# A change to a kernel

A Trainium2 kernel in raw Bass. Each change is traced through the code before it is run; then its result is given, and at the end why.

## The inputs

From the reference program:

~~~python
D_MODEL = 1024
BATCH = 1
SEQ = 256
DEPTH = 1
HEAD_DIM = 64
N_HEADS_MOBA = 8
N_HEADS_FOX = 8
MOBA_WIDTH = N_HEADS_MOBA * HEAD_DIM
FOX_WIDTH = N_HEADS_FOX * HEAD_DIM
MIX_WIDTH = MOBA_WIDTH + FOX_WIDTH
IN_WIDTH = 3 * MOBA_WIDTH + 3 * FOX_WIDTH + N_HEADS_FOX
MOBA_BLOCK = 256
MOBA_TOPK = 3
MOBA_QCHUNK = 64
FOX_QBLOCK = 128
N_BUCKETS = 32
MAX_DISTANCE = 128
N_MEM = 256
XATTN_HEADS = 4
XATTN_HEAD_DIM = D_MODEL // XATTN_HEADS
PEER_HEADS = 8
PEER_NKEYS = 128
PEER_N_EXPERTS = PEER_NKEYS * PEER_NKEYS
PEER_TOPK = 16
PEER_DKEY = 128
PEER_TOKEN_CHUNK = 128
EPS = 1e-6
NEG_INF = -1e30
kernel_name = "hymba_moba_fox_peer_layer"
_drawn_inputs = setup_inputs
def setup_inputs(seed: int = 0) -> dict:
    key = jax.random.key(seed)
    ks = jax.random.split(key, 24)
    nrm = lambda k, shape, s: jax.random.normal(k, shape, jnp.float32) * s
    gain = lambda k, shape: 1.0 + 0.01 * jax.random.normal(k, shape, jnp.float32)
    L = DEPTH
    return {
        "x": nrm(ks[0], (BATCH, SEQ, D_MODEL), 1.0),
        "mem": nrm(ks[1], (BATCH, N_MEM, D_MODEL), 1.0),
        "norm_mix": gain(ks[2], (L, D_MODEL)),
        "w_in": nrm(ks[3], (L, D_MODEL, IN_WIDTH), D_MODEL ** -0.5),
        "b_forget": 2.0 + 0.1 * jax.random.normal(ks[4], (L, N_HEADS_FOX), jnp.float32),
        "rel_bias": nrm(ks[5], (N_BUCKETS, N_HEADS_MOBA), 0.5),
        "g_moba_out": gain(ks[6], (L, MOBA_WIDTH)),
        "g_fox_out": gain(ks[7], (L, FOX_WIDTH)),
        "w_out": nrm(ks[8], (L, MIX_WIDTH, D_MODEL), MIX_WIDTH ** -0.5),
        "norm_xattn": gain(ks[9], (L, D_MODEL)),
        "norm_mem": gain(ks[10], (L, D_MODEL)),
        "w_xq": nrm(ks[11], (L, D_MODEL, D_MODEL), D_MODEL ** -0.5),
        "w_xk": nrm(ks[12], (L, D_MODEL, D_MODEL), D_MODEL ** -0.5),
        "w_xv": nrm(ks[13], (L, D_MODEL, D_MODEL), D_MODEL ** -0.5),
        "w_xo": nrm(ks[14], (L, D_MODEL, D_MODEL), D_MODEL ** -0.5),
        "norm_ffn": gain(ks[15], (L, D_MODEL)),
        "w_peer_query": nrm(ks[16], (L, D_MODEL, PEER_HEADS * PEER_DKEY), D_MODEL ** -0.5),
        "peer_subkeys_1": nrm(ks[17], (L, PEER_HEADS, PEER_NKEYS, PEER_DKEY // 2), (PEER_DKEY // 2) ** -0.5),
        "peer_subkeys_2": nrm(ks[18], (L, PEER_HEADS, PEER_NKEYS, PEER_DKEY // 2), (PEER_DKEY // 2) ** -0.5),
        "peer_expert_down": nrm(ks[19], (L, PEER_N_EXPERTS, D_MODEL), D_MODEL ** -0.5),
        "peer_expert_up": nrm(ks[20], (L, PEER_N_EXPERTS, D_MODEL), PEER_HEADS ** -0.5),
        "norm_final": gain(ks[21], (D_MODEL,)),
    }
def setup_inputs(seed=0):
    import zlib
    import numpy as np
    out = dict(_drawn_inputs(seed))
    spreads = {}
    factors = {'norm_mix': 3.129,
     'g_moba_out': 5.164,
     'g_fox_out': 5.415,
     'norm_xattn': 8.0,
     'norm_mem': 8.0,
     'norm_ffn': 35.944,
     'norm_final': 30.019}
    for name, (base, spread) in spreads.items():
        noise = np.random.default_rng([zlib.crc32(name.encode()), seed]).standard_normal(out[name].shape)
        drawn = base * np.exp(spread * noise) if base else spread * noise
        out[name] = __import__('jax').numpy.asarray(drawn.astype(out[name].dtype))
    for name, factor in factors.items():
        out[name] = (out[name] * factor).astype(out[name].dtype)
    return out
~~~

## The kernel

This version passes the check below. Parts that the changes do not touch are left out, as marked.

~~~python
import math
from contextlib import ExitStack
import numpy as np
import concourse.bass as bass
from concourse import mybir
P = 128
D = 1024
SEQ = 256
T = SEQ // P
M = 256
KC = D // P
HD = 64
NH = 8
BLK = 512
XH_N, XHD = 4, 256
PH, PK = 8, 16
NKEY = 128
N_BUCKETS, MAX_DISTANCE = 32, 128
EPS = 1e-6
NEG = -1e30
W_SLOTS = 6
HC = BLK // 2
NS = 6
NB = 4
LAG = 4
SPT = PH * PK
FDIST = 384
# ... lines 28 to 41 left out
def hybrid_layer(nc, A, out, bias_scratch):
    f32, i32, u32, f32r = mybir.dt.float32, mybir.dt.int32, mybir.dt.uint32, mybir.dt.float32r
    ALU, ACT, AX = mybir.AluOpType, mybir.ActivationFunctionType, mybir.AxisListType
# ... lines 45 to 49 left out
    BN = {key: n for n, key in enumerate(blocks)}
    halves = [(name, b, i) for name, b in blocks if name in ("w_xk", "w_xv", "w_in") for i in range(2)]
    HN = {key: q for q, key in enumerate(halves)}
    def heads(t, lo, hi):
        out = []
        for h in range(lo, min(lo + 2, hi)):
            out += [("S", t, h)]
        for h in range(lo, hi):
            out += [("PT", t, h)]
            if h + 2 < hi:
                out += [("S", t, h + 2)]
            if h > lo:
                out += [("O", t, h - 1)]
        return out + [("O", t, hi - 1)]
    def xheads(t):
        out = [("xS", t, 0), ("xS", t, 1)]
        for h in range(XH_N):
            out += [("xnorm", t, h), ("xPT", t, h)]
            if h + 2 < XH_N:
                out += [("xS", t, h + 2)]
            if h > 0:
                out += [("xO", t, h - 1)]
        return out + [("xO", t, XH_N - 1)]
    ROOT_AT = 20
    def half_job(q):
        name, b, i = halves[q]
        return {"w_xk": ("mK", b, i), "w_xv": ("mV", b, i), "w_in": ("winv" if i == 0 else "wina", b, i)}[name]
    def projections(lo, hi):
        out = []
        for q in range(lo, hi):
            out += [("split", q + 2, 0)] if q + 2 < len(halves) else []
            out += [half_job(q)]
        return out
    main = [("root_m", 0, 0), ("scale_m", 0, 0), ("root_m", 0, 1), ("scale_m", 0, 1), ("gains", 0, 0),
            ("memT", 0, 0), ("memT", 0, 1), ("memT", 1, 0), ("memT", 1, 1), ("m_parts", 0, 0),
            ("m_parts", 1, 0), ("split", 0, 0), ("split", 1, 0), ("bias", 0, 0), ("root_h", 0, 0), ("root_h", 1, 0),
            ("scale_h", 0, 0), ("scale_h", 1, 0), half_job(0)]
    main += [("hT", t, i) for t in range(T) for i in range(2)] + [("split", 2, 0)] + projections(1, 2)
    main += projections(2, 3) + [("h_parts", 0, 0), ("h_parts", 1, 0), ("f_parts", 0, 0)]
    main += projections(3, 8) + [("forget", 0, 0)]
    main += projections(8, 10) + [("fsum", 0, 0)] + projections(10, len(halves))
    main += heads(0, 0, 2 * NH) + [("o_out", 0, 0), ("o_out", 0, 1), ("o_root", 0, 0), ("o_root", 0, 1)]
    main += [("S", 1, 0), ("S", 1, 1), ("skT", 0, 0), ("skT", 0, 1), ("o_scale", 0, 0)] + heads(1, 0, NH)[2:]
    main += [("oT", 0, 0), ("oT", 0, 1), ("wout", 0, 0), ("wout", 0, 1)]
    fox = heads(1, NH, 2 * NH)
    main += fox[:ROOT_AT] + [("root_x", 0, 0)] + fox[ROOT_AT:ROOT_AT + 6] + [("scale_x", 0, 0)] + fox[ROOT_AT + 6:]
    main += [("o_out", 1, 0), ("o_out", 1, 1), ("o_root", 1, 0), ("o_root", 1, 1)]
    main += [("xT", 0, 0), ("xT", 0, 1), ("xq", 0, 0), ("xq", 0, 1), ("o_scale", 1, 0)]
    xh = xheads(0)
    main += xh[:2] + [("oT", 1, 0), ("oT", 1, 1)] + xh[2:]
    main += [("sqrt_table", 0, 0), ("xo", 0, 0), ("xo", 0, 1), ("root_p", 0, 0), ("wout", 1, 0), ("scale_p", 0, 0),
             ("y_start", 0, 0), ("pT", 0, 0), ("pT", 0, 1), ("start", 0, 0), ("wq_first", 0, 0),
             ("sc_first", 0, 0), ("sc_first", 0, 1), ("top", 0, 0), ("wout", 1, 1), ("wq", 0, 0), ("sc", 0, 0),
             ("sc", 0, 1)]
    slots = [(1, ("wq", 0, 1)), (7, ("sc", 0, 2)), (7, ("sc", 0, 3)),
             (11, ("root_x", 1, 0)), (13, ("scale_x", 1, 0)), (15, ("xT", 1, 0)), (15, ("xT", 1, 1)),
             (21, ("xq", 1, 0)), (27, ("xq", 1, 1))]
    for h in range(XH_N):
        slots += [(35 + 8 * h, ("xS", 1, h)), (41 + 8 * h, ("xnorm", 1, h)), (43 + 8 * h, ("xPT", 1, h)),
                  (49 + 8 * h, ("xO", 1, h))]
    slots += [(79, ("xo", 1, 0)), (85, ("xo", 1, 1)), (89, ("root_p", 1, 0)), (91, ("scale_p", 1, 0)),
              (93, ("pT", 1, 0)), (93, ("pT", 1, 1)), (99, ("wq", 1, 0)), (105, ("sc", 1, 0)), (105, ("sc", 1, 1)),
              (109, ("wq", 1, 1)), (115, ("sc", 1, 2)), (115, ("sc", 1, 3))]
    OWN = ("root_x", "scale_x", "xnorm", "root_p", "scale_p")
    def after_slot(n, products):
        if products:
            own = [(at, i, st) for i, (at, st) in enumerate(slots) if at == n]
        else:
            own = [(at, i, st) for i, (at, st) in enumerate(slots)
                   if (at if st[0] in OWN else at + LAG) == n]
        own.sort(key=lambda e: (e[2][0] in ("xPT",), e[1]))
        return [st for _, _, st in own]
    def block_heads(t, b):
        return range(1 if t == 0 and b == 0 else 4 * b, 4 * b + 4)
    TOP_AT = {3: "keys", 5: "sums", 7: "experts"}
    ordered = main + [st for n in range(SPT) for st in after_slot(n, True)]
    v_jobs = [st for st in ordered if st[0] in ("gains", "memT", "hT", "forget", "skT", "winv", "S", "oT", "wout",
                                                "xT", "xO", "xo", "pT")]
    a_jobs = [st for st in ordered if st[0] in ("bias", "mK", "mV", "wina", "PT", "xS", "xPT", "xq", "wq", "sc",
                                                "wq_first", "sc_first")]
    VN = {key: n for n, key in enumerate(v_jobs)}
    AN = {key: n for n, key in enumerate(a_jobs)}
    ctx = ExitStack()
    with ctx:
        def sb(name, shape, dt=f32):
            return ctx.enter_context(nc.sbuf_tensor(name, shape, dt))
        def pb(name, shape, dt=f32):
            return ctx.enter_context(nc.psum_tensor(name, shape, dt))
        def sem(name):
            return ctx.enter_context(nc.semaphore(name))
        first = ExitStack()
        with first:
            W_r, SPARE_r, QKVB_r, XH_r, SG_r = [
                first.enter_context(nc.sbuf_tensor(name + "_r", shape, f32r))
                for name, shape in (("weights", [P, W_SLOTS, KC * BLK]), ("spare", [P, 4, D]), ("qkvb", [P, 8, D]),
                                    ("x_and_h", [P, T, 2, D]), ("scaled_gffn", [P, 2, D]))]
        W = sb("weights", [P, W_SLOTS, KC * BLK])
        SPARE = sb("spare", [P, 4, D])
        QKVB = sb("qkvb", [P, 8, D])
        XH = sb("x_and_h", [P, T, 2, D])
        SG = sb("scaled_gffn", [P, 2, D])
        Q = QKVB[:, 0:2, :].rearrange("p t (c x) -> p t c x", c=KC)
        K = QKVB[:, 2:4, :].rearrange("p t (c x) -> p t c x", c=KC)
        V = QKVB[:, 4:6, :]
        B = QKVB[:, 6:8, :].rearrange("p a (h x) -> p (a h) x", h=4)
        X = [XH[:, t, 0, :] for t in range(T)]
        HTpage = [XH[:, t, 1, :] for t in range(T)]
        HT = [h.rearrange("p (c x) -> p c x", c=KC) for h in HTpage]
        KM = sb("mem_k", [P, KC, M])
        VM = sb("mem_v", [P, 2, D])
        XS = SG[:, 0, :]
        XQ = XS[:, :].rearrange("p (c x) -> p c x", c=KC)
        gffn = SG[:, 1, :]
        ident = sb("ident", [P, P])
        FM = sb("fox_mask", [P, SEQ])
        Ssb = sb("s_sb", [P, 2, SEQ])
        Pr = sb("probs", [P, 2, SEQ])
        PT = sb("probs_t", [P, 2, SEQ])
# ... lines 168 to 196 left out
        IDX = sb("expert_idx", [P, 3, PK], i32)
        GATE = sb("gates", [P, 3, PK])
# ... lines 199 to 204 left out
        sc = Ssb[:, 1, :].rearrange("p (a x) -> p a x", a=2)
        ROWS = [QKVB[:, 2 * i:2 * i + 2, :].rearrange("p a x -> p (a x)") for i in range(NB)]
        ROWS += [SPARE[:, 2 * i:2 * i + 2, :].rearrange("p a x -> p (a x)") for i in range(NS - NB)]
        wq_early = SPARE[:, :, :].rearrange("p a x -> p (a x)").rearrange("p (k c) -> p k c", k=KC)
        def wslot(name, b):
            return BN[(name, b)] % W_SLOTS
        def wblk(name, b):
            return W[:, wslot(name, b), :].rearrange("p (k c) -> p k c", k=KC)
        SALL = [XH[:, 0, :, :].rearrange("p a x -> p (a x)"), W[:, wslot("w_xq", 1), 0:2 * D]]
        QR = [XS[:, :].rearrange("p (h x) -> p h x", h=PH),
# ... lines 215 to 219 left out
        YS = X
# ... lines 221 to 226 left out
        def half_block(q, of):
            wname, b, half = halves[q]
            return of[:, wslot(wname, b), :].rearrange("p (k c) -> p k c", k=KC)[:, :, half * HC:(half + 1) * HC]
        v_pair, a_pair = pb("v_bank", [P, D]), pb("a_bank", [P, D])
        vb = [v_pair[:, i * BLK:(i + 1) * BLK] for i in range(2)]
        ab = [a_pair[:, i * BLK:(i + 1) * BLK] for i in range(2)]
        y = pb("y", [P, D])
        hp = pb("h_psum", [P, D])
        YP = [y, v_pair]
        HP = [hp, a_pair]
        v_full, v_free = sem("v_full"), sem("v_free")
        a_full, a_free = sem("a_full"), sem("a_free")
        ld_x = [sem(f"ld_x{t}") for t in range(T)]
        ld_early = sem("ld_early")
# ... lines 241 to 261 left out
        w_done, hp_ready, top_ch = sem("w_done"), sem("hp_ready"), sem("top_ch")
# ... lines 263 to 265 left out
        SQ = {key: n + 1 for n, key in enumerate(roots)}
        scales = [st for st in main + [st for _, st in slots]
                  if st[0] in ("scale_m", "scale_h", "o_scale", "scale_x", "scale_p")]
        XN = {key: n + 1 for n, key in enumerate(scales)}
        SN = {key[1:]: n for n, key in enumerate(st for st in main if st[0] == "S")}
        def col(name, t, i):
            return {"root_m": i, "root_h": 2 + t, "o_root": 4 + 2 * t + i, "root_x": 8 + 2 * t,
                    "root_p": 9 + 2 * t, "root_y": 12 + t}[name]
        MEM = [Q[:, m, :, :].rearrange("p c x -> p (c x)") for m in range(2)]
        MEMT = [K[:, m, :, :] for m in range(2)]
        block = ctx.enter_context(nc.Block())
        def load_gain(engine, r):
            name, lo, n = (("norm_mix", 0, 8), ("g_moba_out", 8, 4), ("g_fox_out", 12, 4), ("norm_xattn", 16, 8),
                           ("norm_mem", 24, 8))[r]
            engine.dma_start(grow[lo:lo + n, :], A[name][0].rearrange("(k p) -> k p", p=P)).then_inc(ld_gain, 16)
        @block.sync
        def _(sp):
            def used_up(name, b):
                if name == "w_out":
                    return v_full, VN[("wout", 1, b)] + 1
                return a_full, AN[({"w_xk": "mK", "w_xv": "mV", "w_in": "wina"}[name], b, 1)] + 1
            def load_block(n):
                name, b = blocks[n]
                if n >= W_SLOTS:
                    sp.wait_ge(*used_up(*blocks[n - W_SLOTS]))
                src = A[name][0].rearrange("(k p) c -> p k c", p=P)[:, :, b * BLK:(b + 1) * BLK]
                sp.dma_start(W[:, n % W_SLOTS, :].rearrange("p (k c) -> p k c", k=KC), src)\
                    .then_inc(w_full[n % W_SLOTS], 16)
# ... lines 294 to 307 left out
            for n in range(2, W_SLOTS):
                load_block(n)
            sp.wait_ge(a_free, AN[("bias", 0, 0)] + 1)
            sp.dma_start(bias_scratch, brow.unsqueeze(1).broadcast_to([NH, P, FDIST])).then_inc(brow_out, 16)
            load_block(W_SLOTS)
# ... lines 313 to 317 left out
            for n in range(W_SLOTS + 1, len(blocks)):
                if n == BN[("w_peer_query", 0)]:
                    sp.wait_ge(a_full, AN[("wina", 5, 1)] + 1)
                    sp.wait_ge(v_full, VN[("winv", 5, 0)] + 1)
                    sp.dma_start(wq_early, A["w_peer_query"][0].rearrange("(k p) c -> p k c", p=P)[:, :, 0:BLK])\
                        .then_inc(ld_early, 16)
                    for half, name in enumerate(("peer_subkeys_1", "peer_subkeys_2")):
                        sp.dma_start(sk_nat[:, :, half * HD:(half + 1) * HD], A[name][0].rearrange("h n d -> n h d"))\
                            .then_inc(ld_sk, 16)
                    sp.wait_ge(v_full, VN[("skT", 0, 1)] + 1)
                    sp.dma_start(gffn[:, :], A["norm_ffn"][0:1, :].broadcast_to([P, D])).then_inc(ld_gffn, 16)
                load_block(n)
            sp.wait_ge(v_full, VN[("xo", 1, 0)] + 1)
            sp.dma_start(gfin, A["norm_final"].rearrange("(a d) -> a d", a=1).broadcast_to([P, D]))\
                .then_inc(ld_gfin, 16)
# ... lines 333 to 337 left out
        def _(pool):
            def link(ins, n):
                ins.then_inc(pool_ch, 1)
                pool.wait_ge(pool_ch, n)
# ... lines 342 to 349 left out
            pool.iota(iota16[:], [[1, PK]], base=0, channel_multiplier=0,
                      allow_small_or_imprecise_dtypes=True).then_inc(io_ready, 1)
            for n in range(T * SPT):
                H, k = n // PK, n % PK
                if k == 0:
                    pool.wait_ge(idx_ready, H + 1)
                if n == NB:
                    pool.wait_ge(a_full, AN[("wq", 0, 0)] + 1)
                if n >= NS:
                    pool.wait_ge(up_used, n - NS + 1)
# ... lines 360 to 363 left out
        def _(act):
# ... lines 365 to 369 left out
            def root(key, src, junk, width):
                norm_n[0] += 1
                n = col(*key)
                nc.scalar.activation(junk, src, ACT.Square, accum_out=stat[:, n:n + 1]).then_inc(sum_done, 1)
                act.wait_ge(sum_done, norm_n[0])
                nc.scalar.activation(stat[:, n:n + 1], stat[:, n:n + 1], ACT.Sqrt, bias=eps[:, 0:1],
                                     scale=1.0 / width).then_inc(sq_done, 1)
            def job(key):
                act.wait_ge(a_full, AN[key] + 1)
                return ab[AN[key] % 2]
            def step(name, t, i):
                key = (name, t, i)
                if name == "top":
# ... lines 383 to 401 left out
                elif name == "m_parts":
                    act.wait_ge(v_free, VN[("memT", t, 1)] + 1)
                    act.copy(MH_r[:, t, :], M_whole[:, t, :]).then_inc(mh_ready, 1)
                elif name == "h_parts":
                    act.wait_ge(v_free, VN[("hT", t, 1)] + 1)
                    act.copy(HH_r[:, t, :], H_whole[:, t, :]).then_inc(hh_ready, 1)
                elif name == "split":
# ... lines 409 to 411 left out
                    if t >= 2:
                        used = half_job(t - 2)
                        act.wait_ge(v_full if used[0] == "winv" else a_full,
                                    (VN if used[0] == "winv" else AN)[used] + 1)
                    act.copy(WH_r[t % 2], half_block(t, W)).then_inc(high_ready, 1)
# ... lines 417 to 426 left out
                elif name == "wina":
# ... lines 428 to 431 left out
                    else:
                        dst = (Q if b % 3 == 0 else K)[:, :, (b // 3) * 4 + 2:(b // 3) * 4 + 4, :]
                        act.mul(dst.rearrange("p t c x -> p c t x"),
                                src[:, :].rearrange("p (c t x) -> p c t x", c=2, t=2),
                                HD ** -0.5 if b % 3 == 0 else 1.0).then_inc(a_free, 1)
                elif name == "S":
                    n, nk = SN[(t, i)], (t + 1) * P
                    act.wait_ge(v_free, VN[key] + 1)
                    if n >= 2:
                        prev = [k for k, v in SN.items() if v == n - 2][0]
                        act.wait_ge(a_full, AN[("PT",) + prev] + 1)
                    nc.scalar.activation(Pr[:, n % 2, 0:nk], Ssb[:, n % 2, 0:nk], ACT.Exp,
                                         bias=nmx[:, n % 2:n % 2 + 1], scale=-1.0,
# ... lines 445 to 451 left out
                elif name == "root_x":
                    act.wait_ge(v_free, VN[("wout", t, 1)] + 1)
                    root(key, X[t], XS[:, :], D)
                elif name == "xq":
# ... lines 456 to 467 left out
                elif name == "root_p":
                    act.wait_ge(v_free, VN[("xo", t, 1)] + 1)
                    root(key, X[t], XS[:, :], D)
                elif name in ("wq", "wq_first"):
# ... lines 472 to 486 left out
            def top_softmax(H):
                act.wait_ge(top_in, H + 1)
                nc.scalar.activation(texp[:], tv[:], ACT.Exp, bias=tneg[:, 0:1], accum_out=tsum[:, 0:1])\
                    .then_inc(top_exp, 1)
            def weight(n):
                i, H, k = n % NS, n // PK, n % PK
                act.wait_ge(dot_done, n + 1)
                nc.scalar.activation(gel[:, i:i + 1], dots[:, i:i + 1], ACT.Gelu).then_inc(gelu_done, 1)
                act.wait_ge(gelu_done, n + 1)
                if k == 0:
                    act.wait_ge(gate_ready, H + 1)
                nc.scalar.activation(wgt[:, i:i + 1], gel[:, i:i + 1], ACT.Copy, scale=GATE[:, H % 3, k:k + 1])\
                    .then_inc(w_done, 1)
                act.wait_ge(w_done, n + 1)
                nc.scalar.activation(diag[:, i, :], ident[:, :], ACT.Copy, scale=wgt[:, i:i + 1])\
                    .then_inc(diag_done, 1)
            for st in main:
                step(*st)
            for n in range(T * SPT):
# ... lines 506 to 511 left out
                if n == SPT + NB:
                    act.wait_ge(up_used, SPT)
                    root(("root_y", 0, 0), YP[0][:, :], HTpage[0], D)
            nc.scalar.activation(stat[:, 15:16], eps[:, 0:1], ACT.Sqrt)
            act.wait_ge(up_used, T * SPT)
            root(("root_y", 1, 0), YP[1][:, :], HTpage[1], D)
        @block.vector
        def _(dve):
            chain = [0]
            def link(ins):
                ins.then_inc(dve_ch, 1)
                chain[0] += 1
                dve.wait_ge(dve_ch, chain[0])
            def job(key):
                dve.wait_ge(v_full, VN[key] + 1)
                return vb[VN[key] % 2]
            def rstd(key):
                dve.wait_ge(sq_done, SQ[key])
                c = col(*key)
                link(nc.vector.reciprocal(stat[:, c:c + 1], stat[:, c:c + 1]))
                return stat[:, c:c + 1]
            def gained(key, half, dst, c0):
                src = job(key)
                gain = gcol[:, c0 + 4 * half:c0 + 4 * half + 4].unsqueeze(2).broadcast_to([P, 4, P])
                nc.vector.tensor_tensor(dst[:, 4 * half:4 * half + 4, :],
                                        src[:, :].rearrange("p (c x) -> p c x", c=4),
                                        gain, ALU.mult).then_inc(v_free, 1)
            def step(name, t, i):
                key = (name, t, i)
                if name == "start":
                    start_tile(0)
                elif name == "top":
                    dve.wait_ge(io_ready, 1)
                    dve.wait_ge(a_free, AN[("sc_first", 0, 1)] + 1)
                    for part in TOP_AT.values():
                        top_part(part, 0, 0, static_scores(0))
                if name == "gains":
                    src = job(key)
                    nc.vector.tensor_copy(gcol[:, :], src[:, 0:32]).then_inc(v_free, 1)
                    dve.wait_ge(v_free, VN[key] + 1)
                elif name == "scale_m":
                    r = rstd(("root_m", 0, i))
                    nc.vector.tensor_scalar(MEM[i], MEM[i], r, None, ALU.mult).then_inc(xs_done, 1)
                elif name == "scale_h":
                    r = rstd(("root_h", t, 0))
                    nc.vector.tensor_scalar(V[:, t, :], X[t], r, None, ALU.mult).then_inc(xs_done, 1)
                elif name == "memT":
                    gained(key, i, MEMT[t], 24)
# ... lines 560 to 577 left out
                elif name == "skT":
                    src = job(key)
                    nc.vector.tensor_copy(skT[:, 4 * i:4 * i + 4, :], src[:, :].rearrange("p (c x) -> p c x", c=4))\
                        .then_inc(v_free, 1)
                elif name == "forget":
                    src = job(key)
                    nc.vector.tensor_scalar(small[:, 0, :], src[0:NH, 0:SEQ], bf[:, 0:1], None, ALU.add)\
                        .then_inc(v_free, 1)
                    dve.wait_ge(v_free, VN[key] + 1)
                    link(nc.vector.tensor_scalar(small[:, 1, :], small[:, 0, :], 0.0, None, ALU.min))
                    nc.vector.scalar_tensor_tensor(out=small[:, 2, :], in0=small[:, 1, :], scalar=2.0,
                                                   in1=small[:, 0, :], op0=ALU.mult, op1=ALU.subtract)\
                        .then_inc(fz, 1)
                elif name == "fsum":
                    dve.wait_ge(fe, 1)
                    nc.vector.tensor_scalar(small[:, 2, :], small[:, 2, :], 1.0, None, ALU.add).then_inc(fe1, 1)
                    dve.wait_ge(fl, 1)
                    link(nc.vector.tensor_tensor(small[:, 0, :], small[:, 2, :], small[:, 1, :], ALU.subtract))
                    nc.vector.tensor_tensor_scan(small[:, 1, :], small[:, 0, :], small[:, 0, :], 0.0,
                                                 ALU.add, ALU.bypass).then_inc(nc_ready, 1)
                elif name == "winv":
                    src, b = job(key), t
                    if b in (2, 5):
                        nc.vector.tensor_copy(V[:, :, (b // 3) * BLK:(b // 3) * BLK + HC],
                                              src[:, :].rearrange("p (t c) -> p t c", t=T)).then_inc(v_free, 1)
                    else:
                        dst = (Q if b % 3 == 0 else K)[:, :, (b // 3) * 4:(b // 3) * 4 + 2, :]
                        nc.vector.tensor_scalar(dst.rearrange("p t c x -> p c t x"),
                                                src[:, :].rearrange("p (c t x) -> p c t x", c=2, t=2),
                                                HD ** -0.5 if b % 3 == 0 else 1.0, None, ALU.mult)\
                            .then_inc(v_free, 1)
                elif name == "S":
                    n, nk = SN[(t, i)], (t + 1) * P
# ... lines 611 to 617 left out
                    nc.vector.tensor_tensor_reduce(out=Ssb[:, n % 2, 0:nk], in0=src[:, 0:nk], in1=add,
                                                   scale=-1.0, scalar=3e38, op0=ALU.add, op1=ALU.min,
                                                   accum_out=nmx[:, n % 2:n % 2 + 1]).then_inc(v_free, 1)
                elif name == "o_out":
                    if i == 0:
# ... lines 623 to 641 left out
                elif name in ("wout", "xo"):
                    src = job(key)
                    part = X[t][:, i * BLK:(i + 1) * BLK]
                    nc.vector.tensor_tensor(part, src[:, :], part, ALU.add).then_inc(v_free, 1)
                elif name == "scale_x":
                    r = rstd(("root_x", t, 0))
                    nc.vector.tensor_scalar(XS[:, :], X[t], r, None, ALU.mult).then_inc(xs_done, 1)
                elif name == "xT":
                    gained(key, i, HT[t], 16)
                elif name == "xS":
                    n = t * XH_N + i
                    dve.wait_ge(a_full, AN[key] + 1)
                    nc.vector.tensor_reduce(nmx[:, n % 2:n % 2 + 1], ab[AN[key] % 2][:, 0:M], AX.X,
                                            ALU.max, negate=True).then_inc(xmax, 1)
                elif name == "xnorm":
                    n = t * XH_N + i
                    dve.wait_ge(a_free, AN[("xS", t, i)] + 1)
                    link(nc.vector.reciprocal(xinv[:, n % 2:n % 2 + 1], xsum[:, n % 2:n % 2 + 1]))
                    nc.vector.tensor_scalar(Pr[:, n % 2, :], Pr[:, n % 2, :], xinv[:, n % 2:n % 2 + 1], None,
                                            ALU.mult).then_inc(xp, 1)
                elif name == "xO":
                    src = job(key)
                    nc.vector.tensor_copy(XQ[:, 2 * i:2 * i + 2, :],
                                          src[:, 0:2 * P].rearrange("p (c x) -> p c x", c=2)).then_inc(v_free, 1)
                elif name == "scale_p":
                    r = rstd(("root_p", t, 0))
# ... lines 668 to 670 left out
                elif name == "pT":
                    src = job(key)
                    nc.vector.tensor_copy(HT[t][:, 4 * i:4 * i + 4, :],
                                          src[:, :].rearrange("p (c x) -> p c x", c=4)).then_inc(v_free, 1)
            top_n = [0]
            def t_mark(ins):
                ins.then_inc(top_ch, 1)
                top_n[0] += 1
                return top_n[0]
            def after(k):
                dve.wait_ge(top_ch, k)
# ... lines 682 to 698 left out
            def top_sums():
                for rnd in range(2):
                    lo = 8 * rnd
                    after(t_mark(nc.vector.max(tv[:, lo:lo + 8], cand[:, :])))
                    last = t_mark(nc.vector.max_index(pos[:, lo:lo + 8], tv[:, lo:lo + 8], cand[:, :]))
                    if rnd == 0:
                        last = t_mark(nc.vector.match_replace(cand[:, :], tv[:, 0:8], cand[:, :], -3e38))
                    after(last)
                nc.vector.tensor_scalar(tneg[:, 0:1], tv[:, 0:1], -1.0, None, ALU.mult).then_inc(top_in, 1)
            def top_experts(H, H3):
                t_mark(nc.vector.tensor_scalar(pab[:, 0, :], pos[:, :], 4, None, ALU.logical_shift_right))
# ... lines 710 to 728 left out
                dve.sem_clear(top_ch)
            def top_part(part, H, H3, scores):
                if part == "keys":
                    top_keys(scores)
                elif part == "sums":
                    top_sums()
                elif part == "experts":
                    top_experts(H, H3)
            def static_scores(H):
                return SALL[H // PH][:, (H % PH) * 2 * NKEY:(H % PH + 1) * 2 * NKEY]
            def dot(n):
                i = n % NS
                dve.wait_ge(row_in[i], 16 * (n // NS + 1))
                nc.vector.tensor_tensor_reduce(out=ROWS[i][:, 0:D], in0=HP[n // SPT][:, :], in1=ROWS[i][:, 0:D],
                                               scale=1.0, scalar=0.0, op0=ALU.mult, op1=ALU.add,
                                               accum_out=dots[:, i:i + 1]).then_inc(dot_done, 1)
            def start_tile(t):
                if t:
                    dve.wait_ge(a_free, len(a_jobs))
                nc.vector.tensor_copy(HP[t][:, :], XS[:, :]).then_inc(hp_ready, 1)
                dve.wait_ge(hp_ready, t + 1)
            def finish(t, rows):
                r = rstd(("root_y", t, 0))
                dve.wait_ge(ld_gfin, 16)
                nc.vector.scalar_tensor_tensor(out=YS[t], in0=rows, scalar=r, in1=gfin,
                                               op0=ALU.mult, op1=ALU.mult).then_inc(out_ready, 1)
# ... lines 755 to 757 left out
            for n in range(T * SPT):
                H = n // PK
# ... lines 760 to 765 left out
                if H + 1 < T * PH:
                    part = TOP_AT.get(n % PK)
                    if part == "keys" and H + 1 in scores_from:
                        dve.wait_ge(a_free, AN[scores_from[H + 1]] + 1)
                    top_part(part, H + 1, (H + 1) % 3, static_scores(H + 1))
                if n == SPT + NS:
# ... lines 772 to 774 left out
        def _(pe):
            def v_job(key):
                n = VN[key]
                if n >= 2:
                    pe.wait_ge(v_free, n - 1)
                return vb[n % 2]
            def a_job(key):
                n = AN[key]
                if n >= 2:
                    pe.wait_ge(a_free, n - 1)
                return ab[n % 2]
            def weights(name, b):
                n = BN[(name, b)]
                pe.wait_ge(w_full[n % W_SLOTS], 16 * (n // W_SLOTS + 1))
                return wblk(name, b)
            def transposes(key, rows, half):
                bank = v_job(key)
                for c in range(4):
                    k = 4 * half + c
                    ins = nc.tensor.transpose(bank[:, c * P:(c + 1) * P], rows[:, k * P:(k + 1) * P], ident[:, :])
                ins.then_inc(v_full, 1)
            def product(bank, lo, n, lhs, rhs, chunks=KC):
                for k in range(chunks):
                    ins = nc.tensor.matmul(bank[:, lo:lo + n], lhs(k), rhs(k), start=(k == 0), stop=(k == chunks - 1))
                return ins
            def split_product(bank, lo, n, a_high, a_low, b_high, b_low):
                for k in range(KC):
                    for p, (a, b) in enumerate(((a_high, b_high), (a_high, b_low), (a_low, b_high))):
                        ins = nc.tensor.matmul(bank[:, lo:lo + n], a(k), b(k),
                                               start=(k == 0 and p == 0), stop=(k == KC - 1 and p == 2))
                return ins
            def h_high(k):
                return HH_r[:, :, k * P:(k + 1) * P]
            def h_low(k):
                return HL_r[:, :, k * P:(k + 1) * P]
            def mem_high(k):
                return MH_r[:, :, k * P:(k + 1) * P]
            def mem_low(k):
                return ML_r[:, :, k * P:(k + 1) * P]
            def half_product(bank, q, high, low, rows):
                w_low, w_high = half_block(q, W_r), WH_r[q % 2]
                pe.wait_ge(low_ready, q + 1)
                for c in range(2):
                    if rows:
                        ins = split_product(bank, c * HC, HC, lambda k: high(k)[:, c, :], lambda k: low(k)[:, c, :],
                                            lambda k: w_high[:, k, :], lambda k: w_low[:, k, :])
                    else:
                        ins = split_product(bank, c * SEQ, SEQ, lambda k: w_high[:, k, c * P:(c + 1) * P],
                                            lambda k: w_low[:, k, c * P:(c + 1) * P], high, low)
                return ins
            def step(name, t, i):
                key = (name, t, i)
                if name == "gains":
                    pe.wait_ge(id_ready, 1)
                    pe.wait_ge(ld_gain, 16 * 5)
                    bank = v_job(key)
                    nc.tensor.transpose(bank[:, 0:32], grow[:, :], ident[0:32, 0:32]).then_inc(v_full, 1)
                elif name == "memT":
                    pe.wait_ge(xs_done, XN[("scale_m", 0, t)])
                    transposes(key, MEM[t], i)
                elif name == "hT":
                    pe.wait_ge(xs_done, XN[("scale_h", t, 0)])
                    transposes(key, V[:, t, :], i)
                elif name == "skT":
                    pe.wait_ge(ld_sk, 32)
                    transposes(key, sk_nat.rearrange("p h x -> p (h x)"), i)
                elif name == "bias":
                    pe.wait_ge(ld_rel, 32)
                    bank = a_job(key)
                    nc.tensor.matmul(bank[0:NH, 0:FDIST], relb[:, :], onehot, start=True, stop=True)\
                        .then_inc(a_full, 1)
                elif name == "mK":
                    pe.wait_ge(ml_ready, 2)
                    half_product(a_job(key), HN[("w_xk", t, i)], mem_high, mem_low, False).then_inc(a_full, 1)
                elif name == "mV":
                    half_product(a_job(key), HN[("w_xv", t, i)], mem_high, mem_low, True).then_inc(a_full, 1)
                elif name == "forget":
                    pe.wait_ge(hl_ready, T + 1)
                    bank = v_job(key)
                    split_product(bank[0:NH, :], 0, SEQ, lambda k: wfh[:, k, :], lambda k: wfl[:, k, :],
                                  h_high, h_low).then_inc(v_full, 1)
                elif name in ("winv", "wina"):
                    pe.wait_ge(hl_ready, T)
                    bank, full = (v_job(key), v_full) if name == "winv" else (a_job(key), a_full)
                    half_product(bank, HN[("w_in", t, i)], h_high, h_low, t in (2, 5)).then_inc(full, 1)
                elif name == "S":
                    if SN[(t, i)] == 0:
                        pe.wait_ge(a_free, AN[("wina", 5, 1)] + 1)
                        pe.wait_ge(v_free, VN[("winv", 5, 0)] + 1)
                        pe.wait_ge(nc_ready, 1)
                    nk = (t + 1) * P
# ... lines 866 to 869 left out
                    if i >= NH:
                        ins = nc.tensor.matmul(bank[:, 0:nk], ident[0:NH, i - NH:i - NH + 1].broadcast_to([NH, P]),
                                               small[:, 1, 0:nk], start=False, stop=True)
                    ins.then_inc(v_full, 1)
                elif name == "PT":
                    n = SN[(t, i)]
                    pe.wait_ge(p_ready, n + 1)
                    bank = a_job(key)
                    for j in range(t + 1):
                        ins = nc.tensor.transpose(bank[:, j * P:(j + 1) * P], Pr[:, n % 2, j * P:(j + 1) * P],
                                                  ident[:, :])
                    ins.then_inc(a_full, 1)
                elif name == "O":
                    n = SN[(t, i)]
                    pe.wait_ge(a_free, AN[("PT", t, i)] + 1)
                    if t and i % NH == 0:
                        pe.wait_ge(o_raw, 2 * (t - 1) + i // NH + 1)
                    for j in range(t + 1):
                        ins = nc.tensor.matmul(y[:, i * HD:(i + 1) * HD], PT[:, n % 2, j * P:(j + 1) * P],
                                               V[:, j, i * HD:(i + 1) * HD], start=(j == 0), stop=(j == t))
                    if i % NH == NH - 1:
                        ins.then_inc(o_full, 1)
                elif name == "oT":
                    pe.wait_ge(xs_done, XN[("o_scale", t, 0)])
                    transposes(key, HTpage[t], i)
                elif name == "wout":
                    w = weights("w_out", i)
                    pe.wait_ge(v_free, VN[("oT", t, 1)] + 1)
                    bank = v_job(key)
                    product(bank, 0, BLK, lambda k: HT[t][:, k, :], lambda k: w[:, k, :]).then_inc(v_full, 1)
                elif name == "xT":
                    pe.wait_ge(xs_done, XN[("scale_x", t, 0)])
                    transposes(key, XS, i)
                elif name == "xq":
                    w = weights("w_xq", i)
                    pe.wait_ge(v_free, VN[("xT", t, 1)] + 1)
                    bank = a_job(key)
                    for c in range(4):
                        ins = product(bank, c * P, P, lambda k: w[:, k, c * P:(c + 1) * P], lambda k: HT[t][:, k, :])
                    ins.then_inc(a_full, 1)
                elif name == "xS":
                    pe.wait_ge(a_free, AN[("xq", t, 1)] + 1)
                    bank = a_job(key)
                    product(bank, 0, M, lambda j: XQ[:, 2 * i + j, :], lambda j: KM[:, 2 * i + j, :], 2)\
                        .then_inc(a_full, 1)
                elif name == "xPT":
                    n = t * XH_N + i
                    pe.wait_ge(xp, n + 1)
                    bank = a_job(key)
                    for j in range(2):
                        ins = nc.tensor.transpose(bank[:, j * P:(j + 1) * P], Pr[:, n % 2, j * P:(j + 1) * P],
                                                  ident[:, :])
                    ins.then_inc(a_full, 1)
                elif name == "xO":
                    pe.wait_ge(a_free, AN[("xPT", t, i)] + 1)
                    bank = v_job(key)
                    for c in range(2):
                        cc = i * XHD + c * P
                        ins = product(bank, c * P, P, lambda j: VM[:, j, cc:cc + P],
                                      lambda j: PT[:, i % 2, j * P:(j + 1) * P], 2)
                    ins.then_inc(v_full, 1)
                elif name == "xo":
                    w = weights("w_xo", i)
                    pe.wait_ge(v_free, VN[("xO", t, XH_N - 1)] + 1)
                    bank = v_job(key)
                    product(bank, 0, BLK, lambda k: XQ[:, k, :], lambda k: w[:, k, :]).then_inc(v_full, 1)
                elif name == "pT":
                    pe.wait_ge(xs_done, XN[("scale_p", t, 0)])
                    transposes(key, XS, i)
                elif name == "y_start":
                    pe.wait_ge(v_free, VN[("xo", t, 1)] + 1)
                    y_start(t)
                elif name in ("wq", "wq_first"):
                    if t == 0 and i == 0:
                        w = wq_early
                        pe.wait_ge(ld_early, 16)
                    else:
                        w = weights("w_peer_query", i)
                    pe.wait_ge(v_free, VN[("pT", t, 1)] + 1)
                    bank = a_job(key)
                    for h in block_heads(t, i) if name == "wq" else range(1):
                        c = h - 4 * i
                        ins = product(bank, c * P, P, lambda k: w[:, k, c * P:(c + 1) * P], lambda k: HT[t][:, k, :])
                    ins.then_inc(a_full, 1)
                elif name in ("sc", "sc_first"):
                    quad, lo = i // 2, (i % 2) * HD
                    pe.wait_ge(a_free, AN[("wq" if name == "sc" else "wq_first", t, quad)] + 1)
                    bank = a_job(key)
                    for h in block_heads(t, quad) if name == "sc" else range(1):
                        hh = h - 4 * quad
                        ins = nc.tensor.matmul(bank[:, hh * NKEY:(hh + 1) * NKEY], QR[t][lo:lo + HD, h, :],
                                               skT[lo:lo + HD, h, :], start=True, stop=True)
                    ins.then_inc(a_full, 1)
            def y_start(t):
                for b in range(2):
                    nc.tensor.matmul(YP[t][:, b * BLK:(b + 1) * BLK], ident[:, :], X[t][:, b * BLK:(b + 1) * BLK],
                                     start=True, stop=False)
            def up(n):
                i, t = n % NS, n // SPT
                pe.wait_ge(diag_done, n + 1)
                for b in range(2):
                    ins = nc.tensor.matmul(YP[t][:, b * BLK:(b + 1) * BLK], diag[:, i, :],
                                           ROWS[i][:, D + b * BLK:D + (b + 1) * BLK], start=False,
                                           stop=n % SPT == SPT - 1)
                ins.then_inc(up_used, 1)
            for st in main:
                step(*st)
            for n in range(T * SPT):
                if n == SPT:
                    pe.wait_ge(v_free, len(v_jobs))
                    y_start(1)
                up(n)
# ... lines 982 to 984 left out
INPUTS = ["x", "mem", "norm_mix", "w_in", "b_forget", "rel_bias", "g_moba_out", "g_fox_out", "w_out", "norm_xattn",
          "norm_mem", "w_xq", "w_xk", "w_xv", "w_xo", "norm_ffn", "w_peer_query", "peer_subkeys_1",
          "peer_subkeys_2", "peer_expert_down", "peer_expert_up", "norm_final"]
def kernel(**inputs):
# ... lines 989 to 997 left out
    for key, a in arrays.items():
        aps[key[3:]] = nc.dram_tensor(key, a.shape, mybir.dt.from_np(a.dtype), kind="ExternalInput").ap()
    out = nc.dram_tensor("out", (1, SEQ, D), mybir.dt.float32, kind="ExternalOutput").ap()
    bias_scratch = nc.dram_tensor("bias_scratch", (NH, P, FDIST), mybir.dt.float32).ap()
# ... lines 1002 to 1005 left out
~~~

## The check

Each version is built for the chip and then run in the instruction-level simulator with its race detector on. The run must end, and the outputs must be finite and agree with the reference within bounds. A version can fail by a data race, a semaphore race, a deadlock, NaN or inf, wrong values, a read of memory that it has not written, or a refusal by the build. The simulator fills memory that was never written with NaN and refuses most reads of bytes that still belong to an earlier tile. The race detector takes semaphore waits and drains, with what follows from them, as order. Queue order serves between TensorE's matmuls and transposes, except in the row-tile case below; on another engine it does not order a compute instruction's write after an earlier compute instruction's read, whatever the distance. It also counts as data races, when nothing orders them, two engines on one PSUM bank and 32-partition quadrant, reads included; two matmuls from different row tiles of one tiling mode into one bank and quadrant; and two Pool instructions in which different Q7 cores both read or both write the same 16 partitions, the cores being counted from each operand's start partition. A wait on an engine's compute instruction covers its earlier compute instructions. Most reads of SBUF or PSUM bytes last written under another tensor's name are refused, padding included.

## Change 1, to the kernel above

~~~diff
--- before.py
+++ after.py
@@ -101,28 +101,33 @@
              ("y_start", 0, 0), ("pT", 0, 0), ("pT", 0, 1), ("start", 0, 0), ("wq_first", 0, 0),
              ("sc_first", 0, 0), ("sc_first", 0, 1), ("top", 0, 0), ("wout", 1, 1), ("wq", 0, 0), ("sc", 0, 0),
              ("sc", 0, 1)]
-    slots = [(1, ("wq", 0, 1)), (7, ("sc", 0, 2)), (7, ("sc", 0, 3)),
-             (11, ("root_x", 1, 0)), (13, ("scale_x", 1, 0)), (15, ("xT", 1, 0)), (15, ("xT", 1, 1)),
-             (21, ("xq", 1, 0)), (27, ("xq", 1, 1))]
+    slots = [((0, 2, 4, 6), ("wq", 0, 1)), (3, ("root_x", 1, 0)), (5, ("scale_x", 1, 0)),
+             (8, ("xT", 1, 0)), (8, ("xT", 1, 1)), (11, ("sc", 0, 2)), (12, ("sc", 0, 3)),
+             ((14, 16, 19, 21), ("xq", 1, 0)), ((24, 26, 29, 31), ("xq", 1, 1))]
     for h in range(XH_N):
-        slots += [(35 + 8 * h, ("xS", 1, h)), (41 + 8 * h, ("xnorm", 1, h)), (43 + 8 * h, ("xPT", 1, h)),
-                  (49 + 8 * h, ("xO", 1, h))]
-    slots += [(79, ("xo", 1, 0)), (85, ("xo", 1, 1)), (89, ("root_p", 1, 0)), (91, ("scale_p", 1, 0)),
-              (93, ("pT", 1, 0)), (93, ("pT", 1, 1)), (99, ("wq", 1, 0)), (105, ("sc", 1, 0)), (105, ("sc", 1, 1)),
-              (109, ("wq", 1, 1)), (115, ("sc", 1, 2)), (115, ("sc", 1, 3))]
+        slots += [(36 + 6 * h, ("xS", 1, h)), (41 + 6 * h, ("xnorm", 1, h)), (43 + 6 * h, ("xPT", 1, h)),
+                  (48 + 6 * h, ("xO", 1, h))]
+    slots += [((70, 72, 75, 77), ("xo", 1, 0)), ((79, 81, 84, 86), ("xo", 1, 1)), (90, ("root_p", 1, 0)),
+              (92, ("scale_p", 1, 0)), (94, ("pT", 1, 0)), (94, ("pT", 1, 1)), ((98, 100, 102, 104), ("wq", 1, 0)),
+              (108, ("sc", 1, 0)), (109, ("sc", 1, 1)), ((111, 113, 116, 118), ("wq", 1, 1)),
+              (122, ("sc", 1, 2)), (123, ("sc", 1, 3))]
     OWN = ("root_x", "scale_x", "xnorm", "root_p", "scale_p")
     def after_slot(n, products):
-        if products:
-            own = [(at, i, st) for i, (at, st) in enumerate(slots) if at == n]
-        else:
-            own = [(at, i, st) for i, (at, st) in enumerate(slots)
-                   if (at if st[0] in OWN else at + LAG) == n]
-        own.sort(key=lambda e: (e[2][0] in ("xPT",), e[1]))
-        return [st for _, _, st in own]
+        own = []
+        for i, (at, st) in enumerate(slots):
+            if products and isinstance(at, tuple):
+                own += [(i, st + (part,)) for part, when in enumerate(at) if when == n]
+            elif products:
+                own += [(i, st + (None,))] if at == n else []
+            else:
+                last = at[-1] if isinstance(at, tuple) else at
+                own += [(i, st)] if (last if st[0] in OWN else last + LAG) == n else []
+        own.sort(key=lambda e: (e[1][0] in ("xPT",), e[0]))
+        return [st for _, st in own]
     def block_heads(t, b):
         return range(1 if t == 0 and b == 0 else 4 * b, 4 * b + 4)
     TOP_AT = {3: "keys", 5: "sums", 7: "experts"}
-    ordered = main + [st for n in range(SPT) for st in after_slot(n, True)]
+    ordered = main + [st[:3] for n in range(SPT) for st in after_slot(n, True) if st[3] in (None, 0)]
     v_jobs = [st for st in ordered if st[0] in ("gains", "memT", "hT", "forget", "skT", "winv", "S", "oT", "wout",
                                                 "xT", "xO", "xo", "pT")]
     a_jobs = [st for st in ordered if st[0] in ("bias", "mK", "mV", "wina", "PT", "xS", "xPT", "xq", "wq", "sc",
@@ -793,8 +798,8 @@
                     k = 4 * half + c
                     ins = nc.tensor.transpose(bank[:, c * P:(c + 1) * P], rows[:, k * P:(k + 1) * P], ident[:, :])
                 ins.then_inc(v_full, 1)
-            def product(bank, lo, n, lhs, rhs, chunks=KC):
-                for k in range(chunks):
+            def product(bank, lo, n, lhs, rhs, chunks=KC, some=None):
+                for k in some or range(chunks):
                     ins = nc.tensor.matmul(bank[:, lo:lo + n], lhs(k), rhs(k), start=(k == 0), stop=(k == chunks - 1))
                 return ins
             def split_product(bank, lo, n, a_high, a_low, b_high, b_low):
@@ -822,8 +827,11 @@
                         ins = split_product(bank, c * SEQ, SEQ, lambda k: w_high[:, k, c * P:(c + 1) * P],
                                             lambda k: w_low[:, k, c * P:(c + 1) * P], high, low)
                 return ins
-            def step(name, t, i):
+            def quarter(part):
+                return range(4) if part is None else range(part, part + 1)
+            def step(name, t, i, part=None):
                 key = (name, t, i)
+                begins, ends = part in (None, 0), part in (None, 3)
                 if name == "gains":
                     pe.wait_ge(id_ready, 1)
                     pe.wait_ge(ld_gain, 16 * 5)
@@ -901,12 +909,15 @@
                     pe.wait_ge(xs_done, XN[("scale_x", t, 0)])
                     transposes(key, XS, i)
                 elif name == "xq":
-                    w = weights("w_xq", i)
-                    pe.wait_ge(v_free, VN[("xT", t, 1)] + 1)
-                    bank = a_job(key)
-                    for c in range(4):
+                    w, bank = wblk("w_xq", i), ab[AN[key] % 2]
+                    if begins:
+                        weights("w_xq", i)
+                        pe.wait_ge(v_free, VN[("xT", t, 1)] + 1)
+                        a_job(key)
+                    for c in quarter(part):
                         ins = product(bank, c * P, P, lambda k: w[:, k, c * P:(c + 1) * P], lambda k: HT[t][:, k, :])
-                    ins.then_inc(a_full, 1)
+                    if ends:
+                        ins.then_inc(a_full, 1)
                 elif name == "xS":
                     pe.wait_ge(a_free, AN[("xq", t, 1)] + 1)
                     bank = a_job(key)
@@ -929,10 +940,16 @@
                                       lambda j: PT[:, i % 2, j * P:(j + 1) * P], 2)
                     ins.then_inc(v_full, 1)
                 elif name == "xo":
-                    w = weights("w_xo", i)
-                    pe.wait_ge(v_free, VN[("xO", t, XH_N - 1)] + 1)
-                    bank = v_job(key)
-                    product(bank, 0, BLK, lambda k: XQ[:, k, :], lambda k: w[:, k, :]).then_inc(v_full, 1)
+                    w, bank = wblk("w_xo", i), vb[VN[key] % 2]
+                    if begins:
+                        weights("w_xo", i)
+                        pe.wait_ge(v_free, VN[("xO", t, XH_N - 1)] + 1)
+                        v_job(key)
+                    for c in quarter(part):
+                        ins = product(bank, 0, BLK, lambda k: XQ[:, k, :], lambda k: w[:, k, :],
+                                      some=range(2 * c, 2 * c + 2))
+                    if ends:
+                        ins.then_inc(v_full, 1)
                 elif name == "pT":
                     pe.wait_ge(xs_done, XN[("scale_p", t, 0)])
                     transposes(key, XS, i)
@@ -940,17 +957,21 @@
                     pe.wait_ge(v_free, VN[("xo", t, 1)] + 1)
                     y_start(t)
                 elif name in ("wq", "wq_first"):
-                    if t == 0 and i == 0:
-                        w = wq_early
-                        pe.wait_ge(ld_early, 16)
-                    else:
-                        w = weights("w_peer_query", i)
-                    pe.wait_ge(v_free, VN[("pT", t, 1)] + 1)
-                    bank = a_job(key)
-                    for h in block_heads(t, i) if name == "wq" else range(1):
-                        c = h - 4 * i
-                        ins = product(bank, c * P, P, lambda k: w[:, k, c * P:(c + 1) * P], lambda k: HT[t][:, k, :])
-                    ins.then_inc(a_full, 1)
+                    early = t == 0 and i == 0
+                    w, bank = wq_early if early else wblk("w_peer_query", i), ab[AN[key] % 2]
+                    if begins:
+                        if early:
+                            pe.wait_ge(ld_early, 16)
+                        else:
+                            weights("w_peer_query", i)
+                        pe.wait_ge(v_free, VN[("pT", t, 1)] + 1)
+                        a_job(key)
+                    for c in quarter(part):
+                        if name == "wq" and 4 * i + c in block_heads(t, i) or name == "wq_first" and c == 0:
+                            ins = product(bank, c * P, P, lambda k: w[:, k, c * P:(c + 1) * P],
+                                          lambda k: HT[t][:, k, :])
+                    if ends:
+                        ins.then_inc(a_full, 1)
                 elif name in ("sc", "sc_first"):
                     quad, lo = i // 2, (i % 2) * HD
                     pe.wait_ge(a_free, AN[("wq" if name == "sc" else "wq_first", t, quad)] + 1)
~~~

### Trace

1. The diff, hunk by hunk.
- `slots`: new positions. `wq`, `xq` and `xo` get four positions each. `root_x`, `scale_x` and `xT` of tile 1 move ahead of `sc` (0,2) and (0,3).
- `after_slot`: 4-tuples for the PE, 3-tuples for ACT and DVE, with lag counted from the last part.
- `ordered`: a split job is counted once, at its part 0. It feeds `v_jobs` and `a_jobs`.
- `product`: a `some` subset of k. `quarter` and the `part` argument are new.
- PE `xq`, `xo`, `wq`: waits only at the first part, increment only at the last. Banks `ab` and `vb`, semaphores `a_full` and `v_full`.

2. Is the splitting sound? For `("xq",1,0)`, parts 0..3 run at 14, 16, 19 and 21; part c writes columns c*128..c*128+127 over all eight k, so each group closes before the next start flag. That flag clears bits, not data, and no finished column is accumulated again. For `xo`, parts cover k = 0,1 / 2,3 / 4,5 / 6,7, with start at k=0 and stop at k=7. Between parts, `up(n)` writes `YP[0]`, which is `y`, a different bank pair; `v_pair` becomes `YP[1]` only at n = 128. No start flag reaches the open `xo` group.

3. Does the main path still work with `part=None`? `quarter(None)` is `range(4)`, with both `begins` and `ends` true. `wq_first` issues c=0 only; `wq` (0,0) has `block_heads` = 1..3, so c=1..3; `wq` (0,1) has heads 4..7, one per part. Every path that increments has an `ins`.

4. Do job numbers stay in step? Between parts of one split a-job no other a-job appears: `wq` (0,1) ends at 6, `sc` starts at 11; `xq` (1,0) ends at 21, (1,1) starts at 24; `xS` starts at 36. The v-jobs `xT` at 8 do not cut into `xo` at 70..86. Increments therefore follow numbering. PE, ACT and DVE loop lines (982 to 984, 506 to 511, 760 to 765) are left out; a 4-tuple fits the new `step` signature if it is passed by star.

5. Could the tighter spacing deadlock? Row n needs `up_used` n-5, so after `up(n)` the dots through n+6 can proceed. PE `sc` (0,2) at 11 waits on ACT's `wq` at 6+4 = 10; PE `sc` (1,0) at 108 waits on ACT at 108; `xo` at 70 waits on the DVE `xO` at 66+4 = 70. All lie within that six-row reach. The DVE `keys` for H=8 come at n=115, while `sc` (1,1) reaches ACT at 113. No cycle is seen.

6. Attention stages: `xS` at 36+6h, ACT at 40+6h, `xnorm` at 41+6h, `xPT` at 43+6h, ACT at 47+6h, `xO` at 48+6h. Is `PT[:, i % 2]` rewritten early? ACT's `xPT` for h+2 waits for a PE increment at 55+6h, after the `xO` read at 48+6h. `Pr` is rewritten for h+2 after the `xS` increment at 48+6h, past the `xPT` read at 43+6h. These are covered.

7. The early rows touch `XS`. `root_x` uses `root(key, X[t], XS[:, :], D)`, so it writes squares over `XS`; `scale_x` writes `XS`; `xT` reads it through `transposes(key, XS, i)`. Also `QR = [XS[:, :].rearrange("p (h x) -> p h x", h=PH),` makes `QR[0]` the same bytes. Before the change, `sc` (0,2) and (0,3), the last readers of `QR[0]`, came at 7 and `root_x` at 11. Now `root_x` is at 3 and `scale_x` at 5, with `wq` (0,1) and its `sc` around them.

8. Are heads 0..3 of `QR[0]` still needed when `root_x` overwrites them? `sc` (0,0) and (0,1) ran in `main`; ACT evacuates each after an `a_full` wait, before its slot 3. Those reads are complete. That question closes at `act.wait_ge(a_full, AN[key] + 1)`.

9. Heads 4..7 next. PE finishes `wq` (0,1) at 6 and increments `a_full`. ACT's copy into `QR[0]` heads 4..7, columns 512..1023 of `XS`, comes at slot 10. It follows DVE's `scale_x` at 5, because `weight(10)` (or a neighbouring weight) waits `dot_done`, and that dot is issued after `scale_x`. So the two writers are ordered, assuming the usual loop order.

10. What orders that ACT write after the PE read? PE `xT` (1,1) at slot 8 reads k=4..7, the same columns 512..1023. ACT's `wq` step waits for `a_full`, raised at PE slot 6, before the transposes are issued. `weight(10)` waits `dot_done` 11; dot 10 waits row 10; row 10's gather waits `up_used` 10-6+1 = 5, that is `up(4)`. Nothing there lies behind PE slot 8. Even row 13's gather would reach only `up(7)`, before slot 8's transposes.

11. Other carriers: the DVE consumes `xT` at 8+4 = 12, after its dot 10, so `dot_done` 11 carries nothing of it. PE's `up(8)` waits for ACT's `diag_done` 9, which orders PE after ACT, the wrong way. ACT may go on through 9 and 10 with rows already fetched while the transposes are pending. Lines 472 to 486 hold the body of the ACT `wq` branch and are unchanged. A wait there on `xT` of tile 1 for `wq` (0,1) would have stalled the earlier order, where PE at 7 needed that copy before reaching `xT` at 15.

12. So a write by ACT and a read by PE on columns 512..1023 of `XS` have no semaphore path. The Trainium skill's architecture overview says engines run in parallel and synchronise only through semaphores, and calls unsynchronised access to the same memory a hazard. In likely timing the PE reads first, so values may come out right, but the detector counts order, not timing.

13. The later `XS` writers are covered: ACT's `xq` copy at 25 follows `a_full` of `xq`, behind `sc` on the PE and after the `xT` reads. The `gfin` load still waits for the last part of `xo` (1,0).

14. Weighing: splitting, banks, numbering and liveness hold. The fault met first is ACT's copy of `wq` (0,1) into `QR[0]` against PE's `xT` (1,1) read of `XS`, unordered on every schedule. The forecast is a data race in SBUF; the remaining doubt is the unprinted ACT branch and loop lines.

Verdict before the run: it fails with a data race (chance of passing: 12 in 100).

### Result

The version failed with a data race.

~~~text
RaceCondition: Single-core race (core 0)
WRITE(scaled_gffn) without proper synchronization with prior op READ(scaled_gffn) which is PE instruction #1443, but this WRITE is only synchronized with PE instructions through #1434.
Prior Instruction I-6609 :  PE Matmult wait:S[v_free]>=68 out=[dt.float32@v_bank_set+512:[[1024, 128], [1, 128]]] in=[dt.float32@ident_set:[[128, 128], [1, 128]], dt.float32@scaled_gffn_set+512:[[2048, 128], [1, 128]]] start_tensor_calc=True stop_tensor_calc=True is_transpose=True tile_size=(128, 128) tile_position=(0, 0) 
Current Instruction I-1593 : ACT TensorCopy wait:S[hp_ready]>=1 out=[dt.float32@scaled_gffn_set+512:[[2048, 128], [1, 512]]] in=[dt.float32@a_bank_set+512:[[1024, 128], [1, 512]]]  update:S[a_free]++1
~~~

## Trying a fix

Steps 10 to 12 found it: PE #1443 is the first transpose of `xT` (1,1), reading `scaled_gffn` from 512; the ACT write of `wq` (0,1) is ordered only through #1434. ACT must wait for `xT` (1,1), which keeps the new slots.

~~~diff
--- before.py
+++ after.py
@@ -475,4 +475,6 @@
                     root(key, X[t], XS[:, :], D)
                 elif name in ("wq", "wq_first"):
+                    if key == ("wq", 0, 1):
+                        act.wait_ge(v_full, VN[("xT", 1, 1)] + 1)
                     src = job(key)
                     if t == 0:
~~~

The `v_full` count comes from the last transpose of `xT` (1,1), so all its reads of `XS`, and `scale_x` before them, precede the ACT copy. A deadlock is unlikely: PE slot 8 needs `diag_done` 9 and `scale_x`, both ahead of ACT's slot 10, and its bank was freed in `main`. Later `XS` writers already follow PE reads through `a_full`. The unprinted branch bodies and loop lines leave some doubt. Chance of passing: 85 in 100.

The patched version passed the check.

The run confirms that the wait closes the race and adds no deadlock; the patched version was not run on a chip. It cures the fault and keeps every new slot; it gives up the overlap of this copy with the transposes. The forecast's slot order rests on left-out loop lines. Its "Later `XS` writers already follow PE reads through `a_full`" is too wide: the `xO` copies wait `v_full`, and `root_p` waits `v_free`.

## Why change 1 failed

Every write must be ordered after the other engines' earlier reads of the same bytes. That rule is the check's; the Trainium skill's big-picture page likewise calls unsynchronised access a real hazard, so a chip could transpose query values in place of the scaled `x` (not run). Before the change, the query copy ran on ACT ahead of `root_x`, and `xT` followed `root_x` through `sq_done` and `xs_done`.

The trace in hindsight. The verdict before the run was right. Steps 10 to 12 decided it. Steps 4, 9 and 11 rested on left-out loop lines and the unseen ACT `wq` branch; step 13's cover for the `xq` copy rested on its unseen destination. The first result settles the branch as far as this pair goes: no hidden wait reached `xT`. Step 12's remark that PE likely reads first was not tested on a chip. The patched version keeps the slots and the quarter splitting, so its pass agrees with steps 2 to 6 on splitting, numbering and liveness.

To carry over. In a kernel where steps are rescheduled and two names share one buffer (here `XS` and `QR[0]`), list each write to it, with its lag, beside the reads and writes whose order against it the move changes, and check that each pair is still ordered, by a chain of waits or drains that may pass through other engines, or by queue order where both are TensorE matmuls or transposes, except in the row-tile case.
